# A change to a kernel

A Trainium2 kernel in raw Bass. Each change is traced through the code before it is run; then its result is given, and at the end why.

## The inputs

From the reference program:

~~~python
D_MODEL = 1024
BATCH = 1
SEQ = 512
DEPTH = 1
N_META = 16
EPS = 1e-6
DA_HEADS = 4
DA_HEAD_DIM = 64
DA_V_DIM = 2 * DA_HEAD_DIM
DA_WIDTH = DA_HEADS * DA_V_DIM
ROPE_THETA = 500000.0
ROPE_DIM = DA_HEAD_DIM // 4
Q_BLOCK = 128
GLA_HEADS = 4
GLA_DK = 64
GLA_DV = 128
GLA_WIDTH = GLA_HEADS * GLA_DV
GLA_GATE_RANK = 16
GLA_TAU = 16.0
GLA_CHUNK = 64
MIX_WIDTH = DA_WIDTH + GLA_WIDTH
IN_SIZES = (DA_HEADS * 2 * DA_HEAD_DIM, DA_HEADS * 2 * DA_HEAD_DIM, DA_WIDTH, GLA_HEADS * GLA_DK, GLA_HEADS * GLA_DK, GLA_WIDTH, GLA_WIDTH, GLA_GATE_RANK, GLA_GATE_RANK)
IN_WIDTH = sum(IN_SIZES)
PEER_HEADS = 8
PEER_NKEYS = 128
PEER_EXPERTS = PEER_NKEYS * PEER_NKEYS
PEER_KEY_DIM = 128
PEER_TOPK = 16
PEER_BLOCK = 256
POOL_WINDOWS = (2, 4, 8, 16)
POOL_GROUPS = len(POOL_WINDOWS)
POOL_WIDTH = D_MODEL
POOL_GROUP = POOL_WIDTH // POOL_GROUPS
SGU_CHUNK = 128
SGU_WIDTH = D_MODEL
SGU_HEADS = 8
SGU_HEAD_DIM = SGU_WIDTH // SGU_HEADS
N_BRANCHES = 2
D_FF = 2816
CONV_WIDTH = 3
def setup_inputs(seed=0):
    out = dict(first_inputs(seed))
    for name, value in second_inputs(seed + 1).items():
        if name != "x":
            out[name + "_2"] = value
    return out
def setup_inputs(seed=0):
    import zlib
    import numpy as np
    out = dict(_drawn_inputs(seed))
    spreads = {}
    factors = {'da_subln_w': 9.078,
     'gla_gate_b_f': 2.71,
     'gla_gate_b_b': 2.886,
     'gla_norm_w': 12.014,
     'final_norm_w': 7.257,
     'pool_scale_2': 8.485,
     'sgu_norm_2': 30.489,
     'b_spatial_2': 10.177,
     'conv_b_2': 4.41,
     'ple_norm_2': 200.0,
     'ln2_w': 12.604,
     'ffn_norm_2': 3.987}
    for name, (base, spread) in spreads.items():
        noise = np.random.default_rng([zlib.crc32(name.encode()), seed]).standard_normal(out[name].shape)
        drawn = base * np.exp(spread * noise) if base else spread * noise
        out[name] = jnp.asarray(drawn.astype(out[name].dtype))
    for name, factor in factors.items():
        out[name] = (out[name] * factor).astype(out[name].dtype)
    return out
~~~

## The kernel

This version passes the check below. Parts that the changes do not touch are left out, as marked.

~~~python
from contextlib import ExitStack
import concourse.bass as bass
import numpy as np
from concourse import mybir
P = 128
D = 1024
KC = D // P
T = 512
TT = T // P
M = 16
TM = T + M
HEADS = 4
# ... lines 13 to 17 left out
PH = 8
TOP = 16
NK = 128
# ... lines 21 to 28 left out
SLOTS = 4
# ... lines 30 to 32 left out
N_U = 48
N_POOL = N_U + NK
N_WP = N_POOL + 8
# ... lines 36 to 51 left out
    _at += _n
NVEC = _at
XL = 4
GRP = 4
GROUPS = NK // GRP
# ... lines 57 to 62 stand in the diff
TURN = 2 + WEAVE
WOVEN = WEAVE * PH
GAP = 4
TILES_AT = WOVEN + 2 * GAP
TILE_U = OCT * 5 // 8
TAIL_AT = TILES_AT + GT * TILE_U
SPILLED = NK - GRP
LOW_POOL = N_PQ + SLOTS - 1
TURN_BANKS = (2, 3, 0)
ROWS = 8
ROWS_G = 4
PICKS = PH * TOP
TURN_PICKS = 15
# ... lines 76 to 82 stand in the diff
        return k % ROWS
    return (k - HEAD_PICKS) % ROWS_G if k < PICKS else (k - PICKS) % ROWS
def row_before(k):
    return max((x for x in range(k) if row_buffer(x) == row_buffer(k)), default=-1)
def row_use(k):
    return row_buffer(k), sum(row_buffer(x) == row_buffer(k) for x in range(k))
assert HEAD_PICKS + GT * TILE_PICKS + TAIL_PICKS == PICKS and PICKS % ROWS == 0
def build(nc, io, out):
# ... lines 91 to 93 left out
    with ctx:
        def sem(name):
            return ctx.enter_context(nc.semaphore(name))
        WORDS = 53200
        arena = ctx.enter_context(nc.sbuf_tensor("arena", [P, WORDS], f32))
        psum = ctx.enter_context(nc.psum_tensor("psum", [P, 8 * 512], f32))
        class Region:
            def __init__(self, start):
                self.at = self.top = start
            def take(self, n, dt=f32):
                words = n if dt in (f32, u32, i32) else (n + 1) // 2
                v = arena[:, self.at:self.at + words]
                self.at += words
                assert self.at <= WORDS, self.at
                return v if dt is f32 else v.bitcast(dt)
        def v3(ap, a):
            return ap.rearrange("p (a b) -> p a b", a=a)
# ... lines 111 to 127 left out
        ring = base.at
        wraw = v3(base.take(SLOTS * D), SLOTS)
        wh = v3(base.take(SLOTS * D, f16), SLOTS)
        wl = v3(base.take(SLOTS * D, f16), SLOTS)
        ring_end, x_parts = base.at, base.at
        xsq = v3(arena[:, base.at:base.at + KC * T], KC)
# ... lines 134 to 136 left out
        FREE = base.at
        r = Region(FREE)
# ... lines 139 to 141 left out
        gtmp = v3(arena[:, r.at:r.at + 5 * T], 5)
        pr = v3(r.take(4 * TM), 4)
        pa = v3(r.take(2 * TM), 2)
        wz_at = Region(r.at)
# ... lines 146 to 154 left out
        z32 = Region(r.at).take(TM)
        gT = v3(arena[:, r.at:r.at + 5 * T], 5)
        otmp = v3(r.take(4 * T), 4)
        first_end = r.at
        r = Region(FREE)
# ... lines 160 to 162 left out
        assert r.at <= FREE + HEADS * (T + TM)
        r = Region(ring)
        kt8, qt8 = (r.take((NLEV - 1) * T) for _ in range(2))
        assert r.at <= ring_end
        KT, QT = ([v[:, i * T:(i + 1) * T] for i in range(NLEV - 1)] + [rtmp[:, j, :]]
                  for j, v in enumerate((kt8, qt8)))
        E = v3(Region(x_parts + HEADS * TM // 2).take(2 * T), 2)
# ... lines 170 to 181 left out
        r = Region(FREE)
# ... lines 183 to 187 left out
        nstd = r.take(P)
        ninv = r.take(P)
        r = Region(FREE)
        idx_tok = v3(r.take(3 * T), 3)
        idxT = v3(r.take(3 * T), 3)
# ... lines 193 to 200 stand in the diff
        r = Region(region_v)
        hots = lambda: [r.take(OCT * P, f16).rearrange("p (g j n) -> p g j n", g=OCT // QUAD, n=QUAD) for _ in range(2)]
        hot_row, hot_slab, hot_high, hot_low = (hots() for _ in range(4))
        assert r.at <= region_g
        r = Region(region_g)
        G = [v3(r.take(P * NT), P) for _ in range(2)]
        act_p = v3(r.take(4 * ND), 4)
        own_tok = psum[:, 6 * 512:8 * 512]
        own_sum = [r.take(D) for _ in range(2)]
        own_at, own_gate, own_dot, own_coef = r.take(PICKS, u32), r.take(PICKS), r.take(PICKS), r.take(PICKS)
        own_rows = v3(r.take(ROWS_G * D), ROWS_G)
        assert r.at <= WORDS
# ... lines 213 to 229 left out
        assert r.at >= region_g + P * NT
        more_rows = v3(r.take((ROWS - ROWS_G) * D), ROWS - ROWS_G)
        assert r.at <= region_g + 2 * P * NT
        assert r.at <= WORDS
        r = Region(region_g)
        vh = v3(r.take(GRP * D, f16), GRP)
        vl = v3(r.take(GRP * D, f16), GRP)
        Ah = v3(r.take(GRP * ND, f16), GRP)
        Al = v3(r.take(GRP * ND, f16), GRP)
        act_s = v3(r.take(GRP * ND), GRP)
        at_s = v3(r.take(2 * ND), 2)
        assert r.at <= region_g + P * NT
        r = Region(FREE)
# ... lines 243 to 246 left out
        t2 = r.at
# ... lines 248 to 250 left out
        wsT = r.take(D)
        bsp = r.take(D)
        mt = r.at
        win.append([r.take(T + 16) for _ in range(2)])
        mtmp = v3(arena[:, mt:mt + 2 * T], 2)
        assert r.at <= WORDS - 5300
        r = Region(FREE)
        ggh, ggl = v3(r.take(FC * T, f16), FC), v3(r.take(FC * T, f16), FC)
        upb = [r.take(T + 2) for _ in range(4)]
        cv = v3(r.take(6 * T), 6)
        prw = v3(r.take(2 * T), 2)
        pth, ptl = v3(r.take(2 * T, f16), 2), v3(r.take(2 * T, f16), 2)
        assert r.at <= WORDS - 5300
        r = Region(FREE)
# ... lines 265 to 272 stand in the diff
        high_cut, low_cut, slab_done = sem("high_cut"), sem("low_cut"), sem("slab_done")
        vslab_in = [sem(f"vslab_in{i}") for i in range(SLOTS)]
        vhigh_cut, vlow_cut = sem("vhigh_cut"), sem("vlow_cut")
        slab_read = sem("slab_read")
        wz_cut = sem("wz_cut")
# ... lines 278 to 284 stand in the diff
                self.eng, self.s, self.n, self.off = eng, s, 0, 0
            def link(self, ins):
                ins.then_inc(self.s, 1)
                self.n += 1
                self.eng.wait_ge(self.s, self.off + self.n)
            def enter(self, off):
                self.off, self.first = off, self.n
            def leave(self, per, times):
                assert self.n - self.first == per, (self.n - self.first, per)
                self.n, self.off = self.first + per * times, 0
# ... lines 295 to 303 left out
        class Norm:
# ... lines 305 to 320 left out
            def act(self, act, meanwhile=lambda: None):
                act.wait_ge(ss_done, self.i + 1)
                nc.scalar.activation(self.std, bank(self.b, TM if self.meta else P), ACT.Sqrt, bias=EPSC,
                                     scale=1.0 / D).then_inc(std_done, 1)
# ... lines 325 to 330 left out
            def sum(self, pe, c):
                first = c == 0
                if self.pooled is not None and c < FIRST:
# ... lines 334 to 336 left out
                    c, first = 0, True
# ... lines 338 to 343 left out
                else:
                    for t in range(TT):
                        last = nc.tensor.matmul(bank(self.b, P), strip[:, 96 - 32 * t:96 - 32 * t + P],
                                                self.sq[:, c, t * P:(t + 1) * P], start=first and t == 0,
# ... lines 348 to 350 left out
            def add_squares(self, pool):
                for c in range(1, FIRST):
# ... lines 353 to 355 left out
                    nc.gpsimd.tensor_tensor(self.sq[:, 0, 0:T], self.sq[:, 0, 0:T], self.sq[:, c, 0:T],
                                            ALU.add).then_inc(squares_added, 1)
# ... lines 358 to 401 left out
        def cut_high(act, g, s):
            act.wait_ge(slab_in[s], g * 16 + 16)
            wait(act, slab_done, g * SLOTS + (s + 1 - SLOTS))
            nc.scalar.activation(wh[:, s, :], wraw[:, s, :], ACT.Copy, scale=WS).then_inc(high_cut, 1)
        def cut_high_scaled(act, g, s):
            act.wait_ge(slab_in[s], g * 16 + 16)
            wait(act, slab_done, g * SLOTS + (s + 1 - SLOTS))
# ... lines 409 to 421 left out
            def upto(self, n):
                while self.n <= min(n, N_END - 1):
                    self.cut(self.eng, self.n // SLOTS, slot(self.n))
                    self.n += 1
# ... lines 426 to 432 left out
        def chunk_pair(pe, n, banks, norm):
            for i in range(2):
                pe.wait_ge(low_cut, n + i + 1)
            for c in range(KC):
                norm.wait_cut(pe, c)
                for i in range(2):
                    last = parts(banks[i], *wslab(slot(n + i), c), xh[:, c, 0:T], xl[:, c, 0:T], c == 0, c == KC - 1)
                    if c == KC - 1:
                        last.then_inc(slab_done, 1)
# ... lines 442 to 447 left out
        def chunk(pe, n, sl, ps, sh=None, slo=None, kc=KC, meta=None, norm=None, half=None, cols=T):
# ... lines 449 to 458 left out
            if half != 0:
                last.then_inc(slab_done, 1)
# ... lines 461 to 497 left out
        hot_slab_out, hot_out, g_done, g_out = sem("hot_slab_out"), sem("hot_out"), sem("g_done"), sem("g_out")
        def sel4(side):
            return sel[:, side, :].rearrange("p (t k a) -> p t k a", t=TT, k=TOP)
        act_stored = [sem(f"act_stored{i}") for i in range(4)]
        act_in = [sem(f"act_in{i}") for i in range(GRP)]
        g_stored, g_in = [sem(f"g_stored{i}") for i in range(2)], [sem(f"g_in{i}") for i in range(2)]
        gelu_out, gated_out, a_cut, expert_done, acc_out = (sem("gelu_out"), sem("gated_out"), sem("a_cut"),
                                                       sem("expert_done"), sem("acc_out"))
        own_turned, own_acted = sem("own_turned"), sem("own_acted")
        own_in = [sem(f"own_in{i}") for i in range(ROWS)]
        own_dotted, own_added = sem("own_dotted"), sem("own_added")
# ... lines 509 to 524 left out
        def pairs(x, odd):
            at = T if odd else P
            return A_at[x].rearrange("p (a b) -> p a b", a=2)[:, :, at:at + P]
# ... lines 528 to 549 left out
        def _(sp):
            sp.dma_start(X[:, :, T:TM], io["metaT"]).then_inc(meta_in, 16)
            for i in range(XL):
                c = slice(i * KC // XL, (i + 1) * KC // XL)
                sp.dma_start(X[:, c, 0:T], io["xT"][:, c, :]).then_inc(x_in[i], 16)
                if i == 0:
                    sp.dma_start(ones, io["ones"]).then_inc(ones_in, 16)
            sp.dma_start(vec, io["vec"]).then_inc(vecs_in, 16)
            for s in range(SLOTS):
                sp.dma_start(wraw[:, s, :], io["w"][s]).then_inc(slab_in[s], 16)
            for dst, name in ((ident, "ident"), (iota, "iota"), (perm, "perm"), (masks, "masks"), (ropec, "ropec"),
                              (ropes, "ropes"), (icnt, "icnt"), (io16, "io16"), (w2[0:DH], "w2"), (wz, "wz"), (strip, "strip"),
                              (steps, "steps"), (strip8, "strip8")):
                sp.dma_start(dst, io[name]).then_inc(consts_in, 16)
            def slabs(lo, hi):
                with sp.Fori(lo // SLOTS, hi // SLOTS) as g:
                    for s in range(SLOTS):
                        sp.wait_ge(low_cut, g * SLOTS + (s + 1 - SLOTS))
                        sp.dma_start(wraw[:, s, :], io["w"][bass.ds(g * SLOTS + s, 1)].rearrange(
                            "a p n -> p (a n)")).then_inc(slab_in[s], 16)
            slabs(SLOTS, N_WO)
            sp.wait_ge(wide_done, HEADS)
            slabs(N_WO, N_PQ + SLOTS)
            sp.wait_ge(res_out, KC)
            sp.dma_start(keysT, io["keysT"]).then_inc(keys_in, 16)
            slabs(N_PQ + SLOTS, N_U + TAIL_AT // SLOTS * SLOTS + 2 * SLOTS)
            sp.wait_ge(g_done, GT * OCT * 2)
            for s in range(SLOTS):
# ... lines 578 to 611 stand in the diff
            sp.dma_start(bsp, io["bsp"].partition_broadcast(P)).then_inc(small_in, 16)
            slabs(N_POOL + SLOTS, N_UP + SLOTS)
            sp.wait_ge(res2_out, KC)
            sp.dma_start(prw, io["pT"]).then_inc(p_in, 16)
            slabs(N_UP + SLOTS, N_END)
            for c in range(KC):
                sp.wait_ge(y_out, c + 1)
                sp.dma_start(out[:, c, :], yout[:, c, :]).then_inc(stored, 16)
            sp.wait_ge(stored, 16 * KC)
        @block.tensor
        def _(pe):
# ... lines 623 to 651 left out
            for part in range(2):
# ... lines 653 to 656 left out
                for g in range(4):
# ... lines 658 to 669 left out
                    last.then_inc(slab_done, 1)
# ... lines 671 to 706 left out
            def turn_over(turn):
                par = turn % 2
# ... lines 709 to 715 left out
                nc.tensor.transpose(psum[0:M, 6 * 512 + par * P:6 * 512 + (par + 1) * P],
                                    pa[:, par, T:TM], ident).then_inc(turn_done, 1)
# ... lines 718 to 883 left out
            def expert_input(e, n, s, b, half=None):
                wait(pe, gelu_out, e - 1)
# ... lines 886 to 919 left out
            def gate_octet(e, b):
                pe.wait_ge(hot_out, e + 1)
                for half in range(2):
                    wait(pe, g_out, e * 2 + (half - 3))
# ... lines 924 to 942 left out
            def expert_output(n, s, first=False, last=False):
                pe.wait_ge(vlow_cut, n + 1)
                pe.wait_ge(a_cut, n + 1)
                if last:
                    pe.wait_ge(own_added, PICKS + 1)
                for c in range(KC):
                    cols = slice(c * P, (c + 1) * P)
                    ins = parts(bank(c, ND), vh[:, s, cols], vl[:, s, cols], Ah[:, s, :], Al[:, s, :], first, last)
                    if last:
                        nc.tensor.transpose(bank(c, P, ND), own_sum[0][:, cols], ident).then_inc(own_turned, 1)
                if not last:
                    ins.then_inc(expert_done, 1)
            pe.wait_ge(g_out, ND // 4)
            pe.wait_ge(gelu_out, NK)
            pe.wait_ge(own_dotted, PICKS)
# ... lines 958 to 974 left out
            for n in range(N_POOL, N_WP):
                wait(pe, zpool_out, n - N_POOL - 3)
# ... lines 977 to 981 left out
            for n in range(N_WP, N_SV):
# ... lines 983 to 991 left out
                last.then_inc(slab_done, 1)
            for half in range(2):
                if half == 1:
                    pe.wait_ge(y_cut, KC)
                for g in range(4):
# ... lines 997 to 1004 left out
                    last.then_inc(slab_done, 1)
# ... lines 1006 to 1060 left out
            def down(f, s, first=False, last=False):
# ... lines 1062 to 1066 left out
                ins.then_inc(slab_done, 1)
# ... lines 1068 to 1080 left out
            for c in range(KC):
# ... lines 1082 to 1090 left out
                last.then_inc(slab_done if c % 4 == 3 else ple_done, 1)
# ... lines 1092 to 1106 left out
        def _(act):
# ... lines 1108 to 1120 left out
            for n in range(N_Q, N_V):
                cuts.upto(n + 3)
                act.wait_ge(slab_done, n + 1)
# ... lines 1124 to 1130 left out
            for part in range(2):
                cuts.upto(N_V + 4 * part + 7)
                act.wait_ge(slab_done, N_V + 4 * part + 4)
# ... lines 1134 to 1139 left out
            for n in range(N_GQ, N_GR):
                cuts.upto(n + 3)
                act.wait_ge(slab_done, n + 1)
# ... lines 1143 to 1181 left out
            for n in range(N_GR, N_WO):
                act.wait_ge(slab_done, n + 1)
                nc.scalar.activation(sgr[:, n - N_GR, :], bank(n % 4), ACT.Sigmoid, scale=ISW).then_inc(sig_out, 1)
            def turn_copy(turn):
                par, t = turn % 2, turn % TT
# ... lines 1187 to 1296 left out
            def query_out(m, n, side):
                act.wait_ge(slab_done, n + 1)
# ... lines 1299 to 1307 left out
            def store_early(e, x, buf=act_p):
                act.wait_ge(gelu_out, e + 1)
                act.dma_start(early[bass.ds(e, 1)].rearrange("a p n -> p (a n)"),
                              buf[:, x, :]).then_inc(act_stored[x], 16)
            def early_gelu(e, n, x, b, k, buf=act_p, before=act_p):
                if 0 < e <= SPILLED:
                    store_early(e - 1, (x - 1) % 4, before)
                act.wait_ge(slab_done, n + 1)
                if e < NK:
                    wait(act, act_stored[x], k * 16)
                nc.scalar.activation(buf[:, x, :], bank(b, ND), ACT.Gelu, scale=ISW).then_inc(gelu_out, 1)
            cuts.cut = cut_high_scaled
            for h in range(PH):
# ... lines 1321 to 1325 left out
                    query_out(m + side, n + side, side)
                for j in range(WEAVE):
                    e = WEAVE * h + j
                    cuts.upto(n + 2 + j + 3)
                    if j < 2:
                        scores_out(m + j, h, h % 2, j)
                    early_gelu(e, n + 2 + j, e % 4, 4 + e % 2, e // 4)
            def spilled(e):
                cuts.upto(N_U + e + 3)
                early_gelu(e, N_U + e, e % 4, 4 + e % 2, e // 4)
            for e in range(WOVEN, WOVEN + GAP):
                if e == WOVEN:
                    gate_exp(PH - 1)
                spilled(e)
            for v, b in enumerate(TURN_BANKS):
                act.wait_ge(idx_turned, v + 1)
# ... lines 1342 to 1345 left out
            def tile_turn(t):
                par, e = t % 2, TILES_AT + t * TILE_U
                wait(act, g_stored[par], t // 2 * 16)
                for i in range(OCT):
                    cuts.upto(N_U + e + (i + i // 4 + (i % 4 == 3)) // 2 + 3)
                    for half in range(2):
                        act.wait_ge(g_done, t * (2 * OCT) + (2 * i + half + 1))
                        lo = i * OCT + 4 * half
                        nc.scalar.activation(G[par][:, :, lo:lo + 4],
                                             v3(bank(2 * (i % 2) + half), 4).rearrange("p n i -> p i n"),
                                             ACT.Copy).then_inc(g_out, 1)
                    h = i + i // 4
# ... lines 1358 to 1364 stand in the diff
                act.wait_ge(vslab_in[s], g * 16 + 16)
                wait(act, expert_done, g * GRP + (s + 1 - GRP))
                nc.scalar.activation(vh[:, s, :], vraw[:, s, :], ACT.Copy, scale=WS).then_inc(vhigh_cut, 1)
            def gated_high(g, s):
                act.wait_ge(gated_out, g * GRP + (s + 1))
                nc.scalar.activation(Ah[:, s, :], at_s[:, s % 2, :], ACT.Copy).then_inc(a_high, 1)
            def value_group(g, last=False):
                for s in range(GRP):
                    if s < GRP - 1:
                        value_high(g, s + 1)
                    elif not last:
                        value_high(g + 1, 0)
                    gated_high(g, s)
            for e in range(TAIL_AT, NK):
                cuts.upto(N_U + e + 3)
                if e == NK - 1:
                    gated_high(0, 0)
                spilled(e)
                if e == TAIL_AT + 5:
# ... lines 1384 to 1390 stand in the diff
                if s == GRP - 1:
                    value_high(1, 0)
                gated_high(0, s)
            with act.Fori(1, GROUPS - 1) as g:
                value_group(g)
            value_group(GROUPS - 1, last=True)
            n3, n4 = Norm("final1", 0), Norm("mixn", 7)
            for c in range(KC):
                act.wait_ge(acc_out, c + 1)
                n3.square(c)
            n3.act(act)
            for c in range(KC):
                act.wait_ge(final1_out, c + 1)
# ... lines 1404 to 1407 left out
            for n in range(N_POOL, N_WP):
                c = n - N_POOL
                cuts.upto(n + 3)
                act.wait_ge(slab_done, n + 1)
# ... lines 1412 to 1414 left out
            for n in range(N_WP, N_SV):
                cuts.upto(n + 3)
                for c in (2 * (n - N_WP), 2 * (n - N_WP) + 1):
                    if c % 2 == 0:
                        act.wait_ge(slab_done, n + 1)
# ... lines 1420 to 1424 left out
            for half in range(2):
                cuts.upto(N_SV + 4 * half + 7)
                act.wait_ge(slab_done, N_SV + 4 * half + 4)
# ... lines 1428 to 1435 left out
            nc.scalar.activation(vrs[:, 0:TT], vss[:, 0:TT], ACT.Sqrt, bias=EPSC,
                                 scale=1.0 / D).then_inc(vstd_out, 1)
            for n in range(N_SU, N_GA):
                cuts.upto(n + 3)
                act.wait_ge(slab_done, n + 1)
                nc.scalar.activation(U2[:, n - N_SU, :], bank(4 + n % 2), ACT.Gelu, scale=ISW).then_inc(u_out, 1)
            act.wait_ge(sgu_cut, KC)
            for n in range(N_GA, N_WO2):
# ... lines 1444 to 1446 left out
                if i % 2 == 0:
                    act.wait_ge(slab_done, n + 1)
# ... lines 1449 to 1458 left out
            def up_turn(i):
                for pair in range(2):
                    for side in range(2):
                        s = 2 * pair + side
                        cuts.ahead(i + N_UP // SLOTS, s)
                        act.wait_ge(slab_done, i * SLOTS + (N_UP + s + 1))
# ... lines 1465 to 1486 left out
            def product_out(c):
                if c % 4 == 3:
                    act.wait_ge(slab_done, N_PP + c // 4 + 1)
# ... lines 1490 to 1500 left out
            for n in range(N_PG, N_END):
# ... lines 1502 to 1506 left out
                act.wait_ge(slab_done, n + 1)
# ... lines 1508 to 1514 left out
        def _(dve):
# ... lines 1516 to 1582 left out
            def difference(turn):
                par = turn % 2
# ... lines 1585 to 1592 left out
                nc.vector.scalar_tensor_tensor(out=pa[:, par, :], in0=pr[:, 2 * par, :],
                                               scalar=rz_[:, 0:1], in1=pr[:, 2 * par + 1, :],
                                               op0=ALU.mult, op1=ALU.add).then_inc(diff_done, 1)
# ... lines 1596 to 1645 left out
            for n in range(N_WO, N_PQ):
                cuts.upto(n + 3)
                dve.wait_ge(slab_done, n + 1)
                c = n - N_WO
                nc.vector.scalar_tensor_tensor(out=X[:, c, 0:T], in0=bank(4 + n % 4), scalar=ISW,
                                               in1=X[:, c, 0:T], op0=ALU.mult,
                                               op1=ALU.add).then_inc(res_out, 1)
# ... lines 1653 to 1662 left out
            def choose(head, sc, own):
# ... lines 1664 to 1677 left out
                settled(nc.vector.tensor_tensor(c4, tiles(ts[:, 0, :]).unsqueeze(3).to_broadcast(full),
                                                    tiles(ts[:, 1, :]).unsqueeze(2).to_broadcast(full), ALU.add))
# ... lines 1680 to 1706 left out
                settled(nc.vector.tensor_reduce(gsum[:, 0:TT], g3, AX.X, ALU.add))
# ... lines 1708 to 1711 left out
                for side in range(2):
                    last = nc.vector.tensor_reduce(tiles(idx_tok[:, side, :])[:, :, cols], sel4(side), AX.X, ALU.add)
                settled(last)
                at = slice(head * TOP, (head + 1) * TOP)
                in_tok = slice(ND + head * TOP, ND + (head + 1) * TOP)
                nc.vector.tensor_copy(own_gate[:, at], idx_tok[:, 2, in_tok])
                nc.vector.scalar_tensor_tensor(out=own_at[:, at], in0=idx_tok[:, 0, in_tok], scalar=float(NK),
                                               in1=idx_tok[:, 1, in_tok], op0=ALU.mult,
                                               op1=ALU.add).then_inc(head_done, 1)
            LOWEST = -3.0e38
            def own_dots(lo, n):
                dve.wait_ge(own_turned, 1)
                for k in range(lo, lo + n):
                    b, use = row_use(k)
                    x = own_row(b)
                    dve.wait_ge(own_in[b], use * 16 + 16)
                    nc.vector.tensor_tensor_reduce(out=x, in0=x, in1=own_tok, scale=1.0, scalar=0.0, op0=ALU.mult,
# ... lines 1729 to 1735 stand in the diff
                    dve.wait_ge(own_added, k - 1)
                    ins = nc.vector.scalar_tensor_tensor(out=to, in0=x, scalar=by, in1=to, op0=ALU.mult, op1=ALU.add)
                ins.then_inc(own_added, 1)
            for h in range(PH):
                third = TURN_PICKS // 3
# ... lines 1741 to 1750 left out
            def one_hots(e):
                b = e % 2
                full = [P, OCT // QUAD, P, QUAD]
                col = lambda v: v3(v[:, e * OCT:(e + 1) * OCT], OCT // QUAD).unsqueeze(2).to_broadcast(full)
# ... lines 1755 to 1761 left out
            def tile_turn(t):
                e = TILES_AT + t * TILE_U
                picks = HEAD_PICKS + t * TILE_PICKS
                for i in range(OCT):
                    one_hots(t * OCT + i)
                    if t == 0 and i == 1:
                        dve.wait_ge(low_cut, cuts.n)
                    if i:
                        cuts.upto(N_U + e + (i - 1 + (i - 1) // 4 + ((i - 1) % 4 == 3)) // 2 + 3)
                    elif t:
                        cuts.upto(N_U + e - 1 + 3)
                    if i in TILE_DOTS:
# ... lines 1774 to 1790 stand in the diff
                                        ALU.subtract).then_inc(a_cut, 1)
            def value_low(g, s):
# ... lines 1793 to 1804 stand in the diff
                cuts.upto(N_U + e + 3)
                if i < 4:
                    own_dots(PICKS - TAIL_PICKS + 2 * i, 2)
                if i == 6:
                    dve.wait_ge(own_acted, 1)
# ... lines 1810 to 1833 stand in the diff
                                               op0=ALU.mult, op1=ALU.add).then_inc(acc_out, 1)
            Norm("final1", 0).dve(dve, dst=X, done=final1_out)
            Norm("mixn", 7).dve(dve)
            nc.vector.tensor_scalar(PSC, vec[:, VEC["pscale"]:VEC["pscale"] + KC], ISW, None,
                                    ALU.mult).then_inc(psc_out, 1)
# ... lines 1839 to 1841 left out
            for n in range(N_POOL, N_WP):
                c = n - N_POOL
# ... lines 1844 to 1866 left out
            for n in range(N_SU, N_GA):
# ... lines 1868 to 1872 left out
                nc.vector.scalar_tensor_tensor(
                    out=v3(m, TT), in0=v3(bank(6 + h % 2), TT), scalar=col,
                    in1=bsp[:, h * P:(h + 1) * P].unsqueeze(1).to_broadcast([P, TT, P]), op0=ALU.mult,
                    op1=ALU.add).then_inc(mix_read, 1)
# ... lines 1877 to 1880 left out
            for n in range(N_GA, N_WO2):
# ... lines 1882 to 1884 left out
                if i % 2:
                    dve.wait_ge(slab_done, n + 1)
# ... lines 1887 to 1890 left out
                    if b >= KC:
                        dve.wait_ge(branch_out, b + 1)
                        dchain.link(nc.vector.tensor_tensor(V2[:, c, :], V2[:, c, :], mtmp[:, b % 2, :], ALU.add))
                        cut_onto(V2[:, c, :], yh[:, c, :], yl[:, c, :], m_cut)
            for n in range(N_WO2, N_UP):
                cuts.upto(n + 3)
                dve.wait_ge(slab_done, n + 1)
                c = n - N_WO2
                nc.vector.scalar_tensor_tensor(out=X[:, c, 0:T], in0=bank(n % 4), scalar=ISW,
                                               in1=X[:, c, 0:T], op0=ALU.mult,
                                               op1=ALU.add).then_inc(res2_out, 1)
# ... lines 1902 to 1913 left out
            def up_turn(i):
                for pair in range(2):
# ... lines 1916 to 1925 left out
                    fi = bass.ds(f, 1)
                    flat = lambda x: x[:, fi, :].rearrange("p a n -> p (a n)")
                    cut_onto(p_, flat(ggh), flat(ggl), ffn_cut)
            first = dchain.n
            up_turn(0)
            per = dchain.n - first
            with dve.Fori(1, FC // 2) as i:
# ... lines 1933 to 1937 left out
            with dve.Fori(1, FC // SLOTS) as i:
# ... lines 1939 to 1944 left out
            dve.wait_ge(slab_done, N_PP)
            for c in range(KC):
                nc.vector.scalar_tensor_tensor(out=X[:, c, 0:T], in0=bank(c), scalar=ISW,
                                               in1=X[:, c, 0:T], op0=ALU.mult,
                                               op1=ALU.add).then_inc(down_out, 1)
            cuts.upto(N_PG + 1)
            Norm("plen", 0).dve(dve)
            for n in range(N_PG, N_END):
# ... lines 1953 to 1957 left out
                nc.vector.tensor_tensor(X[:, c, 0:T], X[:, c, 0:T], ptmp[:, c % 2, :],
                                        ALU.add).then_inc(ple_out, 1)
            Norm("final2", 0).dve(dve, dst=yout, done=y_out)
        @block.gpsimd
        def _(pool):
            nc.gpsimd.memset(EPSC, EPS).then_inc(pool_step, 1)
            nc.gpsimd.memset(z32[0:DH], 1.0).then_inc(pool_step, 1)
            pool.wait_ge(slab_done, N_WO)
# ... lines 1966 to 1983 left out
            def own_fetch(k):
                b, before = row_buffer(k), row_before(k)
                if before >= PICKS:
                    pool.wait_ge(own_added, before - PICKS + 1)
# ... lines 1988 to 1997 stand in the diff
                    n = LOW_POOL + h * TURN + j
                    cut_low_scaled(pool, n // SLOTS, slot(n))
                    if 0 < h < PH - 1:
                        if j == 0 and h == 1:
# ... lines 2002 to 2007 left out
                    elif h == PH - 1 and j >= TURN - ROWS_G:
                        k = HEAD_PICKS + j - (TURN - ROWS_G)
# ... lines 2010 to 2012 left out
            for k in range(HEAD_PICKS + ROWS_G, 2 * PICKS):
# ... lines 2014 to 2017 left out
            for c in range(KC):
# ... lines 2019 to 2024 left out
                for kk in range(c // 2 + 1):
# ... lines 2026 to 2029 left out
                    nc.gpsimd.tensor_tensor(dst[:, lo:16 + T], src[:, lo:16 + T], src[:, lo - w:16 + T - w],
                                            ALU.add).then_inc(window_out, 1)
# ... lines 2032 to 2041 left out
def tables():
# ... lines 2043 to 2059 left out
    for n, s in enumerate(SMALL):
        first = i // (2 * s) * (2 * s) + s - 1
        before = (i[:, None] > i[None]) & (i[:, None] <= first[None])
        behind = (i[:, None] > first[None]) & (i[:, None] <= i[None])
# ... lines 2064 to 2110 left out
    for at, half, side, z in ((0, 0, "f", zf), (32, 1, "b", zb)):
# ... lines 2112 to 2124 left out
def kernel(**inputs):
# ... lines 2126 to 2129 left out
    io = {n: nc.dram_tensor(f"in_{n}", v.shape, mybir.dt.from_np(v.dtype), kind="ExternalInput").ap()
# ... lines 2131 to 2136 left out
~~~

## The check

Each version is built for the chip and then run in the instruction-level simulator with its race detector on. The run must end, and the outputs must be finite and agree with the reference within bounds. A version can fail by a data race, a semaphore race, a deadlock, NaN or inf, wrong values, a read of memory that it has not written, or a refusal by the build. The simulator fills memory that was never written with NaN and refuses most reads of bytes that still belong to an earlier tile.

## Change 1, to the kernel above

~~~diff
--- before.py
+++ after.py
@@ -57,6 +57,7 @@
 NT = 64
 ND = T - P
 GT = ND // NT
+GD = GT - 1
 OCT = 8
 QUAD = 2
 WEAVE = 10
@@ -76,7 +77,7 @@
 HEAD_PICKS = (PH - 2) * TURN_PICKS
 TILE_DOTS = (0, 2, 4, 5, 6)
 TAIL_PICKS = 8
-LEAD = 8
+LEAD = GRP
 TILE_PICKS = len(TILE_DOTS)
 def row_buffer(k):
     if k < HEAD_PICKS:
@@ -193,8 +194,8 @@
         tok16 = v3(idx_tok.rearrange("p a b -> p (a b)")[:, 0:2 * T].bitcast(f16), 4)
         slab16, row16, gateh, gatel = (tok16[:, v, :] for v in range(4))
         iota16 = v3(idx_tok[:, 2, 0:QUAD * P // 2].bitcast(f16), P)
-        GB = [v3(arena[:, FREE + i * GT * GRP * NT:FREE + (i + 1) * GT * GRP * NT], GT) for i in (1, 0)]
-        assert 2 * GT * GRP * NT <= 6 * T
+        GB = [v3(arena[:, FREE + i * GD * GRP * NT:FREE + (i + 1) * GD * GRP * NT], GD) for i in (1, 0)]
+        assert 2 * GD * GRP * NT <= 6 * T
         region_v = r.at
         vraw = v3(r.take(SLOTS * D), SLOTS)
         region_g = r.at
@@ -265,8 +266,11 @@
         pgs = v3(r.take(KC * T), KC)
         yout = v3(r.take(KC * T), KC)
         ptmp = v3(r.take(2 * T), 2)
-        def own_row(b):
-            return own_rows[:, b, :] if b < ROWS_G else more_rows[:, b - ROWS_G, :]
+        v_rows = v3(arena[:, x_parts:x_parts + (ROWS - ROWS_G) * D], ROWS - ROWS_G)
+        def own_row(b, out=False):
+            if b < ROWS_G:
+                return own_rows[:, b, :]
+            return (v_rows if out else more_rows)[:, b - ROWS_G, :]
         consts_in, vecs_in, ones_in, meta_in = sem("consts_in"), sem("vecs_in"), sem("ones_in"), sem("meta_in")
         x_in = [sem(f"x_in{i}") for i in range(XL)]
         slab_in = [sem(f"slab_in{i}") for i in range(SLOTS)]
@@ -278,7 +282,7 @@
         dve_step, act_step, pool_step = sem("dve_step"), sem("act_step"), sem("pool_step")
         def slot(n):
             return n % SLOTS
-        gmat = nc.dram_tensor("gate_matrix", [GT, P, NK * NT], f32, kind="Internal").ap()
+        gmat = nc.dram_tensor("gate_matrix", [GD, P, NK * NT], f32, kind="Internal").ap()
         early = nc.dram_tensor("early_activations", [SPILLED, P, ND], f32, kind="Internal").ap()
         class Chain:
             def __init__(self, eng, s):
@@ -578,34 +582,34 @@
                 n = N_U + TAIL_AT // SLOTS * SLOTS + 2 * SLOTS + s
                 sp.wait_ge(low_cut, n + 1 - SLOTS)
                 sp.dma_start(wraw[:, s, :], io["w"][n]).then_inc(slab_in[s], 16)
-                if s:
-                    sp.dma_start(vraw[:, s - 1, :], io["v"][s - 1]).then_inc(vslab_in[s - 1], 16)
-            sp.dma_start(vraw[:, GRP - 1, :], io["v"][GRP - 1]).then_inc(vslab_in[GRP - 1], 16)
-            for s in g_stored:
-                sp.wait_ge(s, GT // 2 * 16)
-            def load_group(g, par, first=False, acts=True):
+            for s in range(GRP):
+                sp.dma_start(vraw[:, s, :], io["v"][NK - GRP + s]).then_inc(vslab_in[s], 16)
+            sp.wait_ge(g_stored[0], (GD + 1) // 2 * 16)
+            sp.wait_ge(g_stored[1], GD // 2 * 16)
+            def load_group(g, par, first=False):
                 wait(sp, gated_out, (g - 1) * GRP)
-                sp.dma_start(GB[par], gmat[:, :, bass.ds(g * (GRP * NT), GRP * NT)].rearrange(
+                at = NK - GRP if first else (g - 1) * GRP
+                sp.dma_start(GB[par], gmat[:, :, bass.ds(at * NT, GRP * NT)].rearrange(
                     "t p n -> p t n")).then_inc(g_in[par], 16)
+                if first:
+                    return
                 for s in range(GRP):
-                    if not first:
-                        sp.wait_ge(vlow_cut, g * GRP + (s + 1 - GRP))
-                        sp.dma_start(vraw[:, s, :], io["v"][bass.ds(g * GRP + s, 1)].rearrange(
-                            "a p n -> p (a n)")).then_inc(vslab_in[s], 16)
-                    if acts:
-                        if not first:
-                            sp.wait_ge(gated_out, g * GRP + (s + 1 - GRP))
-                        sp.wait_ge(act_stored[s], g * 16 + 16)
-                        sp.dma_start(act_s[:, s, :], early[bass.ds(g * GRP + s, 1)].rearrange(
-                            "a p n -> p (a n)")).then_inc(act_in[s], 16)
+                    sp.wait_ge(vlow_cut, g * GRP + (s + 1 - GRP))
+                    sp.dma_start(vraw[:, s, :], io["v"][bass.ds(at + s, 1)].rearrange(
+                        "a p n -> p (a n)")).then_inc(vslab_in[s], 16)
+                    if not isinstance(g, int) or g > 1:
+                        sp.wait_ge(gated_out, g * GRP + (s + 1 - GRP))
+                    sp.wait_ge(act_stored[s], g * 16)
+                    sp.dma_start(act_s[:, s, :], early[bass.ds(at + s, 1)].rearrange(
+                        "a p n -> p (a n)")).then_inc(act_in[s], 16)
             load_group(0, 0, first=True)
-            slabs(N_POOL, N_POOL + SLOTS)
             load_group(1, 1)
             with sp.Fori(1, GROUPS // 2 - 1) as o:
                 load_group(o * 2, 0)
                 load_group(o * 2 + 1, 1)
             load_group(GROUPS - 2, 0)
-            load_group(GROUPS - 1, 1, acts=False)
+            slabs(N_POOL, N_POOL + SLOTS)
+            load_group(GROUPS - 1, 1)
             sp.wait_ge(acc_out, KC)
             sp.wait_ge(final1_out, KC)
             sp.dma_start(wsT, io["wsT"]).then_inc(small_in, 16)
@@ -1358,7 +1362,8 @@
                     if h % 2 or i % 4 == 3:
                         spilled(e + h // 2)
                 act.wait_ge(g_out, t * (2 * OCT) + 2 * OCT)
-                act.dma_start(gmat[t], G[par].rearrange("p i n -> p (i n)")).then_inc(g_stored[par], 16)
+                if t < GD:
+                    act.dma_start(gmat[t], G[par].rearrange("p i n -> p (i n)")).then_inc(g_stored[par], 16)
             for t in range(GT):
                 tile_turn(t)
             def value_high(g, s):
@@ -1384,7 +1389,7 @@
                     act.wait_ge(own_dotted, PICKS)
                     nc.scalar.activation(own_coef, own_dot, ACT.Gelu).then_inc(own_acted, 1)
                 if e == NK - GRP - 1:
-                    act.wait_ge(g_stored[0], GT // 2 * 16)
+                    act.wait_ge(g_stored[0], (GD + 1) // 2 * 16)
                 if NK - GRP - 1 <= e < NK - 1:
                     value_high(0, e - (NK - GRP - 1))
             for s in range(1, GRP):
@@ -1729,7 +1734,7 @@
                                                    op1=ALU.add, accum_out=own_dot[:, k:k + 1]).then_inc(own_dotted, 1)
             def own_add(k, b, turn):
                 dve.wait_ge(own_in[b], turn * 16 + (row_use(PICKS + b)[1] * 16 + 16))
-                x, to, by = own_row(b), own_sum[b % 2], own_coef[:, bass.ds(k, 1)]
+                x, to, by = own_row(b, True), own_sum[b % 2], own_coef[:, bass.ds(k, 1)]
                 if isinstance(k, int) and k < 2:
                     ins = nc.vector.tensor_scalar(to, x, by, None, ALU.mult)
                 else:
@@ -1774,17 +1779,22 @@
                         own_dots(picks + TILE_DOTS.index(i), 1)
             for t in range(GT):
                 tile_turn(t)
-            def gated(g, par, s, acts=act_s):
+            def gated(g, par, s):
+                first = isinstance(g, int) and g == 0
                 if s == 0:
                     dve.wait_ge(g_in[par], (g // 2) * 16 + 16 if isinstance(g, int) else g * 8 + (16 - 8 * par))
-                if acts is act_s:
-                    dve.wait_ge(act_in[s], g * 16 + 16)
+                if first:
+                    dve.wait_ge(gelu_out, SPILLED + s + 1)
                 else:
-                    dve.wait_ge(gelu_out, SPILLED + s + 1)
-                tl = lambda ap: v3(ap, GT)
+                    dve.wait_ge(act_in[s], g * 16)
+                acts, at, dense = (act_p if first else act_s)[:, s, :], at_s[:, s % 2, :], GD * NT
+                slab = NK - GRP + s if first else (g - 1) * GRP + s
                 wait(dve, a_cut, g * GRP + (s - 1))
-                nc.vector.tensor_tensor(tl(at_s[:, s % 2, :]), tl(acts[:, s, :]),
-                                        GB[par][:, :, s * NT:(s + 1) * NT], ALU.mult).then_inc(gated_out, 1)
+                nc.vector.tensor_tensor(v3(at[:, 0:dense], GD), v3(acts[:, 0:dense], GD),
+                                        GB[par][:, :, s * NT:(s + 1) * NT], ALU.mult)
+                nc.vector.tensor_tensor(at[:, dense:ND], acts[:, dense:ND],
+                                        G[GD % 2][:, bass.ds(slab, 1), :].rearrange("p a i -> p (a i)"),
+                                        ALU.mult).then_inc(gated_out, 1)
             def gated_low(g, s):
                 dve.wait_ge(a_high, g * GRP + (s + 1))
                 nc.vector.tensor_tensor(Al[:, s, :], at_s[:, s % 2, :], Ah[:, s, :],
@@ -1793,12 +1803,11 @@
                 dve.wait_ge(vhigh_cut, g * GRP + (s + 1))
                 nc.vector.scalar_tensor_tensor(out=vl[:, s, :], in0=vraw[:, s, :], scalar=WS, in1=vh[:, s, :],
                                                op0=ALU.mult, op1=ALU.subtract).then_inc(vlow_cut, 1)
-            def value_group(g, par, turn=None, acts=act_s):
+            def value_group(g, par, turn):
                 for s in range(GRP):
                     value_low(g, s)
-                    gated(g, par, s, acts)
-                    if turn is not None:
-                        own_add(g * GRP + (s + LEAD), par * GRP + s, turn)
+                    gated(g, par, s)
+                    own_add(g * GRP + s, par * GRP + s, turn)
                     gated_low(g, s)
             for e in range(TAIL_AT, NK):
                 i = e - TAIL_AT
@@ -1810,24 +1819,30 @@
                     dchain.link(nc.vector.scalar_tensor_tensor(out=own_coef, in0=own_coef, scalar=WS, in1=own_gate,
                                                                op0=ALU.mult, op1=ALU.mult))
                 if i >= 7:
-                    for pick in ((0, 1), (2, 3, 4), (5, 6, 7))[i - 7]:
+                    for pick in ((0,), (1,), (2, 3))[i - 7]:
                         own_add(pick, pick, 0)
                 if e >= NK - 3:
                     value_low(0, e - (NK - 3))
+            dve.wait_ge(g_stored[0], (GD + 1) // 2 * 16)
+            dve.wait_ge(g_out, GT * OCT * 2)
             for s in range(GRP):
                 if s == GRP - 1:
                     value_low(0, s)
                 gated(0, 0, s)
-                own_add(s + LEAD, (s + LEAD) % ROWS, (s + LEAD) // ROWS)
                 gated_low(0, s)
-            with dve.Fori(0, (GROUPS - 1) // 2 - 1) as o:
-                value_group(o * 2 + 1, 1, o + 1)
-                value_group(o * 2 + 2, 0, o + 2)
-            value_group(GROUPS - 3, 1, GROUPS // 2 - 1)
-            dve.wait_ge(own_added, PICKS)
-            nc.vector.tensor_tensor(own_sum[0], own_sum[0], own_sum[1], ALU.add).then_inc(own_added, 1)
-            value_group(GROUPS - 2, 0)
-            value_group(GROUPS - 1, 1, acts=act_p)
+            with dve.Fori(0, GROUPS // 2 - 1) as o:
+                value_group(o * 2 + 1, 1, o)
+                value_group(o * 2 + 2, 0, o + 1)
+            for s in range(GRP):
+                value_low(GROUPS - 1, s)
+                gated(GROUPS - 1, 1, s)
+                if s < 2:
+                    for pick in range(PICKS - GRP + 2 * s, PICKS - GRP + 2 * s + 2):
+                        own_add(pick, pick % ROWS, pick // ROWS)
+                if s == 2:
+                    dve.wait_ge(own_added, PICKS)
+                    nc.vector.tensor_tensor(own_sum[0], own_sum[0], own_sum[1], ALU.add).then_inc(own_added, 1)
+                gated_low(GROUPS - 1, s)
             for c in range(KC):
                 dve.wait_ge(own_turned, c + 2)
                 nc.vector.scalar_tensor_tensor(out=X[:, c, 0:T], in0=bank(c), scalar=ISW, in1=X[:, c, 0:T],
@@ -1988,10 +2003,10 @@
                 elif before >= 0:
                     pool.wait_ge(own_dotted, before + 1)
                 if k == PICKS + ROWS_G:
-                    pool.wait_ge(g_stored[1], GT // 2 * 16)
+                    pool.wait_ge(slab_done, N_POOL)
                 table = io["urows"] if k < PICKS else io["v"].rearrange("a p n -> (a p) n")
                 nc.gpsimd.indirect_dma_start(
-                    own_row(b), None, table,
+                    own_row(b, k >= PICKS), None, table,
                     bass.IndirectOffsetOnAxis(own_at[:, k % PICKS:k % PICKS + 1], 0)).then_inc(own_in[b], 16)
             for h in range(PH + 1):
                 for j in range(TURN if h < PH else 2 * GAP):
~~~

### Trace

Step 1. Hunks in the diff's order.
- Constants: GD = GT - 1 = 5 (NT = 64, ND = 384, GT = 6). LEAD becomes 4.
- GB: two buffers of 5*4*64 = 1280 words at FREE.
- v_rows: 4096 words at x_parts, used for output rows b >= 4.
- gmat: five tiles instead of six.
- SP: the first vraw loads take slabs 124..127, group g takes slabs (g-1)*4 on, and `slabs(N_POOL, N_POOL + SLOTS)` moves from after load_group(0) to after load_group(GROUPS - 2).
- ACT: tile 5 is not stored, and the g_stored[0] count changes.
- DVE: gated splits into a dense part and a part from G[1]; own_add is re-paced; value groups are reordered.
- Pool: the wait at k = PICKS + ROWS_G becomes slab_done >= N_POOL, and own_fetch picks v_rows.

Step 2. Do the store counts fit? Tiles 0, 2, 4 go to g_stored[0] (48) and tiles 1, 3 to g_stored[1] (32). `(GD + 1) // 2 * 16` = 48 and `GD // 2 * 16` = 32. Tile 5 waits `wait(act, g_stored[par], t // 2 * 16)` = 32 before overwriting G[1]. The counts agree.

Step 3. Does G[1] stay intact while it is read through the value phase? vh, vl, Ah, Al, act_s and at_s need 2048+2048+768+768+1536+768 = 7936 words, below P*NT = 8192, so they lie in G[0]. more_rows lies in G[1], but row_buffer gives b >= 4 for input picks only below HEAD_PICKS = 90, before the tiles, and output picks now use v_rows. DVE waits `dve.wait_ge(g_out, GT * OCT * 2)` = 96, the last ACT write of tile 5. The first writes to G[0]'s space by DVE are vl, behind vhigh_cut, which ACT raises after its own g_stored[0] wait. Closed.

Step 4. Is GB overlapped by live index data? GB[0] is now words 1280..2560 of FREE, across the end of idx_tok and part of idxT. iota16 ends at word 1152. The gate words from 1408 are read in choose, long before. GB[1] covers tok16 and iota16. SP has waited g_done = 96 first, so all the one-hots that read them are finished.

Step 5. Group renumbering. Group 1 holds slabs 0..3, group 31 holds 120..123, and group 0 holds 124..127 in act_p. act_stored[s] >= g*16 is the store of slab (g-1)*4+s. act_in[s] >= g*16 is the g-th load. For g = 1 the g_in wait with a loop value is 1*8 + (16-8) = 16; for g = 2 it is 16+16 = 32; for g = 31 it is 15*16+16 = 256, sixteen loads. They agree.

Step 6. Pick numbering. The tail adds picks 0..3. The loop has o = 0..14: g = 1 adds 4..7 on rows 4..7, turn 0; g = 2 adds 8..11, turn 1; g = 30 adds 120..123, turn 15. The last group adds 124..127, rows 4..7, turn 15. Then own_added reaches 128, and the sum makes it 129, which PE's last output waits for. No pick is lost.

Step 7. Is v_rows free? Pool waits slab_done >= N_POOL = 48+128 = 176 before fetching pick 4. The lines that place xh and xl are left out; xsq covers the same 4096 words. Whatever it holds, that wait needs every U slab to be multiplied. Picks 0..3, which the tail needs, are fetched before the wait, so this wait alone makes no cycle.

Step 8. Is the first gated product covered by gated_out, which only the second instruction raises? The PSUM page of the Trainium skill says the VectorE queue is strict FIFO, which gives issue order; whether the increment covers the earlier instruction's completion is not stated there outright. The two write disjoint columns 0:320 and 320:384, so this matters only for what waits on gated_out. It is left as a lesser doubt.

Step 9. The moved `slabs(N_POOL, N_POOL + SLOTS)`: who needs slab 176, and when? SP's earlier loads: `slabs(N_PQ + SLOTS, N_U + TAIL_AT // SLOTS * SLOTS + 2 * SLOTS)`. TAIL_AT is 80 + 8 + 6*5 = 118, so this ends before 48+116+8 = 172. The four that follow are n = 172..175. Slab 176 is loaded only by the moved line.

ACT's tail: `for e in range(TAIL_AT, NK): cuts.upto(N_U + e + 3)`. `upto` runs `while self.n <= min(n, N_END - 1)`, inclusive, with no stop at N_POOL. At e = 124 it reaches 175. At e = 125 it reaches 176, so it calls cut_high with g = 44, s = 0: `act.wait_ge(slab_in[s], g * 16 + 16)` = 720. Slot 0 loads of slabs 0, 4, ..., 172 are 44, giving 704. ACT stands until SP issues slab 176.

Step 10. Can SP get there? Before the moved line SP must issue load_group(1, 1). Its gated_out wait is 0, but at s = 0 comes `sp.wait_ge(vlow_cut, g * GRP + (s + 1 - GRP))` = 1. vlow_cut's first increment is value_low(0, 0), which DVE runs at e = NK-3 = 125, after that trip's own `cuts.upto(N_U + e + 3)`.

That DVE call reaches the low cut of 176, and the DVE cutter's body is partly left out. Suppose it did not block: value_low(0, 0) could run, since ACT raises vhigh_cut for s = 0 at e = 123. The s = 1 load then needs vlow_cut 2, from DVE at e = 126, with vhigh_cut 2 from ACT at e = 124. The s = 2 load needs vlow_cut 3, so vhigh_cut 3, which is `value_high(0, e - (NK - GRP - 1))` at ACT's e = 125, after the blocked cut. So even then SP stops at s = 2 of group 1.

Step 11. Is there another way out? load_group(2, 0) to load_group(30, 0) also need gated_out and act_in progress, hence a_high from ACT after its tail. Before the change the slab load stood directly after load_group(0), ahead of any vlow_cut wait, so ACT's cut of 176 was fed. Now ACT waits for SP's slab 176, SP waits for vlow_cut, DVE's value_low waits for ACT's vhigh_cut. The cycle uses only fixed waits, so every schedule meets it.

Step 12. Weighing. The counts, layouts and pick arithmetic of the new scheme agree on the printed lines, and the doubt in step 8 lies later in time. The cycle among ACT at e = 125, SP in load_group(1, 1) and DVE's value_low is certain and comes before any output. The forecast is a hang.

Verdict before the run: it deadlocks (chance of passing: 4 in 100).

### Result

The version deadlocked.

~~~text
DeadlockException: Deadlock detected!
simulate(): machine quiescent with 12 timeline(s) still parked — deadlock:
  Core 0: ACT waits for SP, SP waits for DVE, DVE waits for ACT.
  The program has branches, so an instruction said to be still to come may never run.
  Core 0: ACT is stuck at I-13077 (EventSemaphore, just before kernel.py:409): slab_in0 (Sem108) is 704 and must be >= 720. SP I-438 (DMACopy, kernel.py:572) would add 16, but comes 78 instructions after I-232, where SP is stuck; 2 more instructions would add to it.
  Core 0: SP is stuck at I-232 (DMACopy, kernel.py:598): vlow_cut (Sem120) is 0 and must be >= 1. DVE I-16100 (TensorScalarPtr, kernel.py:1804) would add 1, but comes 2 instructions after I-16096, where DVE is stuck; 15 more instructions would add to it.
  Core 0: DVE is stuck at I-16096 (TensorScalarPtr, kernel.py:418): high_cut (Sem112) is 176 and
~~~

## Trying a fix

Steps 9 to 11 found it: ACT lacks slab 176 (slab_in0 704, needs 720) and SP lacks vlow_cut 1. DVE already stops in its low cut (high_cut 176; the message is cut there). The slab load must precede `load_group(1, 1)`, whose waits depend on that cut.

~~~diff
--- before.py
+++ after.py
@@ -604,4 +604,5 @@
                         "a p n -> p (a n)")).then_inc(act_in[s], 16)
             load_group(0, 0, first=True)
+            slabs(N_POOL, N_POOL + SLOTS)
             load_group(1, 1)
             with sp.Fori(1, GROUPS // 2 - 1) as o:
@@ -609,5 +610,4 @@
                 load_group(o * 2 + 1, 1)
             load_group(GROUPS - 2, 0)
-            slabs(N_POOL, N_POOL + SLOTS)
             load_group(GROUPS - 1, 1)
             sp.wait_ge(acc_out, KC)
~~~

Slabs 176 to 179 then need low_cut 173 to 176, which DVE's trip e = 124 completes before any value_low. ACT can cut 176 to 178 in its last three trips, so vhigh_cut and vlow_cut advance. The load keeps the place it had before the change, and adds no storage. The main remaining risk is a fault that the deadlock hid, likely around v_rows over left-out xh and xl lines or the split gated product. Chance of passing: 82 in 100.

The patched version passed the check.

The pass confirms that the load placed before `load_group(1, 1)` breaks the cycle, and no second fault showed; the patched version was not run on a chip. It cures the fault at its supply, without a new wait. It gives up one part of the change, the late load of slabs 176 to 179. The tail's `cuts.upto(N_U + e + 3)` on ACT and DVE is another place to mend, so "must precede" in the try is stricter than the fault requires.

## Why change 1 failed

The rule, from the code and the message, is that a wait must not stand in a queue ahead of an instruction on which its own supply depends, directly or through other engines. Before change 1 the order of SP's queue protected these lines: the slab load was issued ahead of the first wait that needs the value phase to have begun. The waits are real semaphore waits, so a chip would hang too (not run).

The trace in hindsight. The forecast was right, and steps 9 and 10 decided it.

Step 11 is false in "DVE's value_low waits for ACT's vhigh_cut": DVE stood earlier, in its own cut of slab 176, waiting for ACT's high cut of it; step 12 repeats that link. Step 1 is false in "the g_stored[0] count changes": `GT // 2 * 16` and `(GD + 1) // 2 * 16` are both 48, so only the expression changes. Step 11's "a_high from ACT after its tail" holds: `load_group(2, 0)` needs `gated_out` >= 4, so `a_cut` >= 2 and `a_high` >= 2, and `gated_high(0, 1)` runs after the tail; only `gated_high(0, 0)` runs inside it, at e = 127, after the blocked cut.

Step 10 left DVE's cutter open because its lines are left out; the message settles that it blocked, so SP stopped at s = 0. The stop at s = 2 belongs to step 10's supposition that it did not block. Step 7 leaned on left-out lines for what else lies there. Step 8's doubt stands in the patched version, whose two products are unchanged; that pass settles nothing about a chip.

To carry over. When a DMA issue is moved later on its queue behind new semaphore waits, find every engine that waits for the load, including one that consumes it ahead of time as `cuts.upto(... + 3)` does here. Check that none of the waits now ahead of the issue depends on that load, directly or through other engines.
